# A change to a kernel

A Trainium2 kernel in raw Bass. Each change is traced through the code before it is run; then its result is given, and at the end why.

## The inputs

From the reference program:

~~~python
D_MODEL = 1024
BATCH = 1
SEQ = 512
DEPTH = 2
DEC_BATCH = 8
DEC_SEQ = 16
PAST_LEN = 128
CHUNK = 64
EPS = 1e-6
BRANCHES = 4
A_HEADS = 8
A_KV_HEADS = 2
A_GROUP = A_HEADS // A_KV_HEADS
A_HEAD_DIM = 64
WINDOW = 128
A_WIN_CHUNKS = WINDOW // CHUNK
A_SCALE = A_HEAD_DIM ** -0.5
N_BUCKETS = 32
MAX_DISTANCE = 128
POOL_WINDOWS = (2, 4, 8, 16)
POOL_GROUPS = 4
POOL_GROUP_DIM = 128
POOL_WIDTH = POOL_GROUPS * POOL_GROUP_DIM
POOL_HIST = max(POOL_WINDOWS) - 1
C_HEADS = 8
C_Q_RANK = 256
C_KV_RANK = 128
C_NOPE_DIM = 64
C_ROPE_DIM = 32
C_V_DIM = 64
C_SCALE = (C_NOPE_DIM + C_ROPE_DIM) ** -0.5
ROPE_BASE = 10000.0
Q_BLOCK = 128
CONV_WIDTH = 512
CONV_K = 31
D_FF = -(-8 * D_MODEL // (3 * 256)) * 256
IN_SIZES = (A_HEADS * A_HEAD_DIM, A_KV_HEADS * A_HEAD_DIM, A_KV_HEADS * A_HEAD_DIM, POOL_WIDTH,
            C_Q_RANK, C_KV_RANK, C_ROPE_DIM, 2 * CONV_WIDTH, BRANCHES * D_MODEL)
IN_COLS = sum(IN_SIZES)
kernel_name = 'hybrid_streaming_encoder_step'
~~~

The reference program's inputs, by name, type and shape:

~~~text
x_prompt: float32 [1, 512, 1024]
x_sample: float32 [8, 16, 1024]
cache_mla_ckv: float32 [2, 8, 128, 128]
cache_mla_kpe: float32 [2, 8, 128, 32]
cache_swa_k: float32 [2, 8, 128, 2, 64]
cache_swa_v: float32 [2, 8, 128, 2, 64]
state_pool: float32 [2, 8, 15, 512]
state_conv: float32 [2, 8, 30, 512]
norm_mix: float32 [2, 1024]
norm_ffn: float32 [2, 1024]
norm_final: float32 [1024]
w_in: float32 [2, 1024, 6816]
swa_sinks: float32 [2, 8]
rel_bias: float32 [32, 8]
w_o_a: float32 [2, 512, 1024]
w_pool: float32 [2, 4, 128, 128]
pool_scale: float32 [2, 512]
w_o_b: float32 [2, 512, 1024]
c_q_norm: float32 [2, 256]
w_uq: float32 [2, 256, 768]
c_kv_norm: float32 [2, 128]
w_uk: float32 [2, 128, 512]
w_uv: float32 [2, 128, 512]
w_o_c: float32 [2, 512, 1024]
conv_w: float32 [2, 31, 512]
conv_b: float32 [2, 512]
conv_ln_g: float32 [2, 512]
conv_ln_b: float32 [2, 512]
w_o_d: float32 [2, 512, 1024]
w_out: float32 [2, 1024, 1024]
w_ff_gate: float32 [2, 1024, 2816]
w_ff_up: float32 [2, 1024, 2816]
w_ff_down: float32 [2, 2816, 1024]
~~~

## The kernel

This version passes the check below. Parts that the changes do not touch are left out, as marked.

~~~python
import math
from contextlib import ExitStack
import concourse.bass as bass
import numpy as np
from concourse import mybir
F32 = mybir.dt.float32
F32R = mybir.dt.float32r
ACT = mybir.ActivationFunctionType
ALU = mybir.AluOpType
AX = mybir.AxisListType
P = 128
L = 2
DM = 1024
KT = DM // P
NP = 512
NB, NQ = 8, 16
NS = NB * NQ
T = NP + NS
# ... lines 19 to 28 left out
TAPS = 31
CH, PH = TAPS - 1, 15
# ... lines 31 to 34 left out
UW = DM
HW = UW // 2
RING = 5
RAW_UNITS = (4, 3)
UNIT_ORDER = (0, 1, 2, 3, 8, 9, 4, 5, 6, 7) + tuple(range(10, 22))
PLACE = {u: n for n, u in enumerate(UNIT_ORDER)}
BIG = float(2.0 ** 100)
V_GMIX, V_GFFN, V_CQN, V_CKVN, V_PSC, V_CB, V_LNG, V_LNB, V_CW, V_SNKP, V_SNKS, NVEC = (
    0, 8, 16, 18, 19, 23, 27, 31, 35, 159, 163, 164)
A_UNITS = 22
M_PAIRS = 4 * KT
CB = 4 * NH + NB
UNITS = A_UNITS + 2 * M_PAIRS + KT
# ... lines 48 to 101 left out
SPLIT_PAIRS = (2, 3, 4, 5, 6, 7)
# ... lines 103 to 112 left out
class Quad:
    def __init__(self, kind, n, index, nk, pair=None, out=None, pairs=None):
        self.kind, self.n, self.index, self.nk = kind, n, index, nk
        self.pair, self.out, self.pairs = pair, out, pairs
        self.g = self.units = 0
        self.before = self.after = None
def _ff_operands():
    ops, loads, quads, units = [], [], [], []
    pool = dve = 0
    def add(load, start, cols, by_pool, summed=None, quad=None):
# ... lines 123 to 130 left out
    def unit(tiles):
        loads.append(Load(tiles, 1))
        units.append(len(ops))
        first = min(4, (tiles + 1) // 2) if tiles < 6 else 4
        add(len(loads) - 1, 0, first * P, True)
        add(len(loads) - 1, first * P, (tiles - first) * P, True)
    def quad(q):
# ... lines 138 to 140 left out
        for i, (load, start, summed) in enumerate(((a, 0, None), (a + 1, HW, F_SUM3), (a, 0, F_SUM2), (a + 1, 0, None),
                                                   (a, HW, F_SUM1), (a + 1, 0, F_SUM4), (a + 1, HW, None))):
            add(load, start, cols, i in POOL_OPS[q.kind], summed, q)
# ... lines 144 to 146 left out
    last, units_since = None, len(units)
    for step in FF_FLOW:
        new = []
        if step[0] in ("gate", "up"):
            new.append(Quad(step[0], len(ops), q, 4, pair=step[1]))
            q += 1
        elif step[0] == "downs":
            for i in range(KT // 2):
                new.append(Quad("down", len(ops) + 7 * i, d, len(step[1]), out=i, pairs=step[1]))
# ... lines 156 to 160 left out
        for v in new:
            v.g, v.before, v.units = len(quads), last, units_since
            if last is not None and not units_since:
                last.after = v
            last, units_since = v, 0
# ... lines 166 to 169 left out
GATE_UP = {(v.pair, v.kind): v for v in FF_QUADS if v.kind != "down"}
DOWNS = {(v.pairs, v.out): v for v in FF_QUADS if v.kind == "down"}
# ... lines 172 to 175 left out
    def __init__(self, sem, per_layer, credit=0):
        self.sem, self.per, self.credit = sem, per_layer, credit
    def at(self, layer, k):
        return layer * self.per + (k + self.credit)
def encoder(nc, io):
    ctx = ExitStack()
    with ctx:
# ... lines 183 to 187 left out
        at = 0
        h_hi, at = sb("h_hi", [P, KT, T], F32R, at)
        h_lo, at = sb("h_lo", [P, KT, T], F32R, at)
        w_raw, w_hi, w_lo = [None] * 2, [None] * 2, [None] * 2
        raw, t_sum = [None] * 4, [None] * 4
        for s in range(2):
            w_raw[s], at = sb(f"w_raw{s}", [P, UW], F32, at)
            raw[s] = w_raw[s]
        for s in range(2):
            w_hi[s], at = sb(f"w_hi{s}", [P, UW], F32R, at)
            w_lo[s], at = sb(f"w_lo{s}", [P, UW], F32R, at)
            if s == 0:
                raw[2], _ = sb("w_raw2", [P, UW], F32, at - 2 * UW * 4)
                raw[3], _ = sb("w_raw3", [P, UW], F32, at - UW * 4)
            else:
                t_sum[F_SUM3], _ = sb("w_sum3", [P, HW], F32, at - 2 * UW * 4)
                t_sum[F_SUM2], _ = sb("w_sum2", [P, HW], F32, at - 2 * UW * 4 + HW * 4)
                t_sum[F_SUM4], _ = sb("w_sum4", [P, HW], F32, at - UW * 4)
        x, at = sb("x", [P, KT, T], F32, at)
        ident, at = sb("ident", [P, P], F32, at)
        ones, at = sb("ones", [P, P], F32, at)
        dup, at = sb("dup", [64, P], F32, at)
        cs, at = sb("cos_sin", [P, T], F32, at)
        bias_p_at = at
        bias_p, at = sb("bias_prompt", [P, 4, P], F32, at)
        bias_s, at = sb("bias_sample", [P, SKEYS], F32, at)
        vec, at = sb("vec", [P, NVEC], F32, at)
        gfin, at = sb("gain_final", [P, KT], F32, at)
        gmix, at = sb("gain_mix", [P, L * KT], F32, at)
        pinv, at = sb("pool_first", [P, 4, 16], F32, at)
        eps, at = sb("eps", [P, 1], F32, at)
        unused, at = sb("unused", [P, 1], F32, at)
        rcol, at = sb("rstd_tokens", [P, T // P], F32, at)
        sg, at = sb("gate", [P, T], F32, at)
        t2a, at = sb("prod0", [P, T], F32, at)
        t2b, at = sb("prod1", [P, T], F32, at)
        t2 = [t2a, t2b]
        sq_at = at
        sq0, at = sb("square0", [P, T], F32, at)
        sq1, at = sb("square1", [P, T], F32, at)
        sq = [sq0, sq1]
        rstd_at = at
        rstd, at = sb("rstd", [P, T], F32, at)
        ff_at = at
        wuq, at = sb("w_uq", [P, 2, NH * P], F32, at)
        wuk, at = sb("w_uk", [P, NH, P], F32, at)
        wuv, at = sb("w_uv", [P, NH * 64], F32, at)
        wpl_at = at
        wpl, at = sb("w_pool", [P, 4, P], F32, at)
        kTs_at = at
        kTs, at = sb("k_sample", [P, NB, SKEYS], F32, at)
        Vs_at = at
        Vs, at = sb("v_sample", [SKEYS, NB, P], F32, at)
        ccT, at = sb("ckv_cache_t", [P, NB, PAST], F32, at)
        cct, at = sb("ckv_cache_tok", [P, NB, P], F32, at)
        kpc, at = sb("kpe_cache", [P, NB, PAST], F32, at)
        ntk, at = sb("ckv_new_tok", [P, NB, P], F32, at)
# ... lines 245 to 248 left out
        cvs, oe = sb("conv_sample", [P, 4, NB, CH + NQ], F32, oe)
# ... lines 250 to 281 left out
        oTs, _ = sb("o_latent_sample", [P, NH, NS], F32, cq_at)
# ... lines 283 to 285 left out
        pw0p, pw1p, pws, pld = sq0, sq1, t2b, [t2a, sg]
        pw0s = pws[:, 0:NB * (PH + NQ)].rearrange("p (b t) -> p b t", b=NB)
        pw1s = pws[:, NB * (PH + NQ):2 * NB * (PH + NQ)].rearrange("p (b t) -> p b t", b=NB)
        S, PT = [sq0, sq1], [t2b, rstd]
# ... lines 290 to 318 left out
        gb, fb = [sg, t2a], [t2b, sq1]
# ... lines 320 to 349 left out
        def signal(name, per, credit=0):
            return Signal(sem(name), per, credit)
# ... lines 352 to 379 left out
        glu1 = sem("second_glu")
        hi_ready = signal("h_high", 3 * KT)
        h_ready = signal("h_split", 3 * KT, 1)
        vec_loaded = signal("vec_loaded", 16)
        bias_loaded = signal("bias_loaded", 16 * (2 + NH))
        wts_loaded = signal("small_weights_loaded", 64)
        cache_loaded = signal("caches_loaded", 80)
# ... lines 387 to 393 stand in the diff
        pool_step = signal("pool_step", 32)
        pooled = signal("pooled", 4)
        ckv_ready = signal("ckv_ready", 1)
        cq_ready = signal("cq_ready", 2)
        kpe_rot = signal("kpe_rotated", 1)
        pads = signal("pads_zeroed", 3)
        wukt_loaded = signal("w_uk_t_loaded", 16)
# ... lines 401 to 457 left out
        def pool_out_s(g):
            return pbs[:, g, :, :].rearrange("p b t -> p (b t)")[:, 0:NS]
        def window_out(t):
            return qT[:, 0:4 * NP].rearrange("p (n t q) -> p n t q", t=4, q=64)[:, :, t, :]
        def window_out_s(t):
            return oc[:, t * NS:(t + 1) * NS]
# ... lines 464 to 472 left out
        def heads(ap):
            return ap.rearrange("p (h q) -> p h q", q=NQ)
# ... lines 475 to 490 left out
        def block_count(pair, name, order):
            return len(order) * SPLIT_PAIRS.index(pair) + order.index(name) + 1
# ... lines 493 to 496 left out
        def read_unit(eng, l, u):
            eng.wait_ge(g_free[u % 2].sem, g_free[u % 2].at(l, 2 * (u // 2) + 2))
        @block.sync
        def _(eng):
# ... lines 501 to 509 left out
            for l in range(L):
# ... lines 511 to 514 left out
                eng.dma_start(vec[:, :], one("vec")).then_inc(vec_loaded.sem, 16)
                def unit(index, s, src, width):
                    eng.wait_ge(w_split.sem, w_split.at(l, index * 2 - 2))
# ... lines 518 to 520 left out
                for s in range(2 if l else 0):
                    unit(s, s, layer_of(io["ws_in"], l * A_UNITS + s), UW)
# ... lines 523 to 527 left out
                with eng.Fori(1, A_UNITS // 2) as i:
                    for s in range(2):
                        unit(i * 2 + s, s, layer_of(io["ws_in"], l * A_UNITS + i * 2 + s), UW)
# ... lines 531 to 535 left out
                read_unit(eng, l, 16)
                read_unit(eng, l, 17)
# ... lines 538 to 541 left out
                eng.dma_start(one("o_v_s")[:, :, PAST - NQ:PAST], heads(vT[:, NP:T])).then_inc(kv_out.sem, 16)
                eng.dma_start(one("o_k_s")[:, :, 0:PAST - NQ], one("k_full")[:, :, NQ:PAST]).then_inc(outs.sem, 16)
                eng.dma_start(one("o_v_s")[:, :, 0:PAST - NQ], one("v_full")[:, :, NQ:PAST]).then_inc(outs.sem, 16)
                with eng.Fori(0, KT // 2) as i:
                    for s in range(2):
                        unit(i * 2 + (A_UNITS + s), s, layer_of(io["ws_gate"], l * M_PAIRS + i * 2 + s), UW)
                with eng.Fori(0, KT // 2) as i:
                    for s in range(2):
                        unit(i * 2 + (A_UNITS + KT + s), s, layer_of(io["ws_proj"], l * M_PAIRS + i * 2 + s), 4 * P)
                def merge_units(first, last):
                    with eng.Fori(first, last) as i:
                        unit(i * 2 + A_UNITS, 0, layer_of(io["ws_gate"], l * M_PAIRS + i), UW)
                        unit(i * 2 + (A_UNITS + 1), 1, layer_of(io["ws_proj"], l * M_PAIRS + i), 4 * P)
# ... lines 555 to 558 left out
                with eng.Fori(0, KT // 2) as i:
                    for s in range(2):
                        unit(i * 2 + (A_UNITS + 2 * M_PAIRS + s), s,
                             layer_of(io["ws_out"], l * KT + i * 2 + s), UW)
                full, down, narrow = l * N_FULL, l * N_DOWN3, l * KT
                last = l * KT
                for r, load in enumerate(FF_LOADS):
# ... lines 566 to 574 left out
                    if width == UW:
# ... lines 576 to 582 left out
                    else:
                        dst, src, last = raw[r % 4][:, 0:width], layer_of(io["ws_fd"], last), last + 1
# ... lines 585 to 590 left out
        def _(eng):
            eng.sem_inc(w_split.sem, w_split.credit)
            eng.sem_inc(lo_pool.sem, lo_pool.credit)
            for l in range(L):
                def split(pair, s, width):
                    eng.wait_ge(w_loaded[s].sem, w_loaded[s].at(l, pair * 16 + 16))
                    for part, cols in enumerate(parts(width)):
                        done = unit_done if part else part_done
                        eng.wait_ge(done.sem, done.at(l, pair * 2 + (s - 1)))
                        eng.sem_inc(passed["pool"], 1)
                        eng.tensor_copy(w_hi[s][:, cols], w_raw[s][:, cols]).then_inc(w_high.sem, 1)
                        eng.wait_ge(w_high.sem, w_high.at(l, pair * 4 + (2 * s + part + 1)))
                        eng.tensor_tensor(w_lo[s][:, cols], w_raw[s][:, cols],
                                          w_hi[s][:, cols].bitcast(F32), ALU.subtract).then_inc(w_split.sem, 1)
                def pairs(first, count, w0, w1):
# ... lines 606 to 612 stand in the diff
                pairs(A_UNITS // 2 + M_PAIRS, KT // 2, UW, UW)
                for n, op in enumerate(FF_OPS):
                    if op.pool:
                        src, hi, lo = ff_operand(n)
                        eng.wait_ge(op_high.sem, op_high.at(l, n + 1))
                        eng.tensor_tensor(lo, src, hi.bitcast(F32), ALU.subtract).then_inc(lo_pool.sem, 1)
        @block.tensor
        def _(eng):
# ... lines 621 to 630 left out
            def product(l, unit, dst, s, k, kk, hi, lo, first=True, last=True):
# ... lines 632 to 634 left out
                for part, (w, r) in enumerate(((wh, hi), (wh, lo), (wl, hi))):
                    for hf, cols in halves:
                        mm = eng.matmul(dst[:, hf, 0:HALF], w, r[k][:, cols] if r in (xu_hi, xu_lo) else r[:, k, cols],
                                        start=first and k == 0 and part == 0,
                                        stop=last and k == kk - 1 and part == 2)
# ... lines 640 to 643 left out
            def products(l, unit, dst, s, kk, hi, lo, first=True, last=True, ready=None):
                for k in range(kk):
                    if ready:
                        ready(k)
                    product(l, unit, dst, s, k, kk, hi, lo, first, last)
# ... lines 649 to 654 left out
            def spread_factor(l, a):
                for g, first, last in spreads:
                    eng.wait_ge(spread_ready.sem, spread_ready.at(l, 2 * a + g + 1))
                    bank = fill(l, ("norm", a, g))
                    eng.matmul(bank[:, 0:(last - first) * P], ones[:, :], t2b[:, first * P:last * P],
# ... lines 660 to 664 left out
            for l in range(L):
# ... lines 666 to 686 left out
                with eng.Fori(3, A_UNITS // 2) as i:
# ... lines 688 to 690 left out
                def merge_tiles(n, first, last):
                    unit = n * 2 + A_UNITS
                    for t in range(first, last):
                        if t % KT == 0:
                            psum(t // KT, n + A_UNITS // 2)
# ... lines 696 to 703 left out
                def first_gate(m, first=0, last=KT):
                    if first == 0:
                        psum(m % 2, A_UNITS // 2 + m // 2)
                    for t in range(first, last):
                        product(l, A_UNITS + m, G[m % 2], m % 2, t, KT, h_hi, h_lo)
                def first_projection(m):
                    psum(m % 2, A_UNITS // 2 + KT // 2 + m // 2)
                    for t in range(4):
                        if m == 0:
                            eng.wait_ge(o_split.sem, o_split.at(l, t + 1))
                        product(l, A_UNITS + KT + m, G[m % 2], m % 2, t, 4, o_hi, o_lo)
# ... lines 715 to 728 left out
                def pool(g):
                    eng.wait_ge(pooled.sem, pooled.at(l, g + 1))
                    for hf, cols in halves:
                        bank = fill(l, ("pool", g, hf))
                        eng.matmul(bank[:, 0:HALF], wpl[:, g, :], pld[g % 2][:, cols], start=True, stop=True)\
                           .then_inc(side.sem, 1)
# ... lines 735 to 740 stand in the diff
                lnv = sq_tiles(0, 4)
                colsum("lnv", lnv, 0, 0)
                colsum("lnv", lnv, 1, 0)
                first_gate(1, 0, 2)
                colsum("lnv", lnv, 2, 0)
                first_gate(1, 2, 4)
# ... lines 747 to 781 left out
                read_unit(eng, l, 17)
# ... lines 783 to 837 left out
                read_unit(eng, l, 20)
                read_unit(eng, l, 21)
# ... lines 840 to 879 left out
                def sample_queries(h):
                    bank = fill(l, ("Cl", h))
                    eng.matmul(heads(bank[:, 0:NS]), wuk[:, h, :], qps[:, :, h, :], start=True, stop=True)\
# ... lines 883 to 1003 left out
                with eng.Fori(1, KT) as m:
                    unit = m * 2 + (A_UNITS + 6 * KT)
                    psum(0, m + (A_UNITS // 2 + 3 * KT))
                    products(l, unit, G[0], 0, KT, h_hi, h_lo)
                    psum(1, m + (A_UNITS // 2 + 3 * KT))
                    products(l, unit + 1, G[1], 1, 4, o_hi, o_lo)
                u0, p0 = A_UNITS + 2 * M_PAIRS, A_UNITS // 2 + M_PAIRS
# ... lines 1011 to 1013 left out
                def weights(n):
                    op = FF_OPS[n]
                    split = lo_pool if op.pool else lo_dve
                    eng.wait_ge(split.sem, split.at(l, op.count))
# ... lines 1018 to 1035 left out
                def block_product(v, i, dst, name, fresh):
                    tiles, wh, wl = weights(v.n + i)
                    for k in range(tiles):
                        if v.kind == "down":
                            hi, lo = f_hi[v.pairs[k], name][:, :], f_lo[v.pairs[k], name][:, :]
                            if v.out == 0:
                                eng.wait_ge(block_split.sem, block_split.at(l, block_count(v.pairs[k], name, LOWS)))
# ... lines 1043 to 1051 left out
                def quad(v):
# ... lines 1053 to 1055 left out
                    elif b.kind == "gate":
                        eng.wait_ge(gate_act.sem, gate_act.at(l, 2 * b.index + 1))
                    elif b.kind == "up":
                        eng.wait_ge(up_first.sem, up_first.at(l, b.index // 2 + 1))
                    else:
                        eng.wait_ge(x_add.sem, x_add.at(l, 6 * b.index + 3))
# ... lines 1062 to 1064 left out
                    elif b.kind == "down":
                        eng.wait_ge(x_add.sem, x_add.at(l, 6 * b.index + 1))
                    elif b.kind == "up":
                        eng.wait_ge(up_second.sem, up_second.at(l, b.index // 2 + 1))
                    else:
                        eng.wait_ge(p_sum.sem, p_sum.at(l, 2 * b.index + 1))
# ... lines 1071 to 1088 left out
                for step in FF_FLOW:
                    if step[0] in ("gate", "up"):
                        last = GATE_UP[step[1], step[0]]
                        quad(last)
# ... lines 1093 to 1095 left out
                    else:
                        first = step[1]
                        for m in range(KT):
                            if m == 2:
                                eng.wait_ge(up_first.sem, up_first.at(l, last.index // 2 + 1))
                                eng.wait_ge(ff_value.sem, ff_value.at(l, 2 * last.pair + 2))
                            if m == 1:
                                eng.wait_ge(p_copy.sem, p_copy.at(l, 5 * last.g + 4))
                                eng.wait_ge(up_second.sem, up_second.at(l, last.index // 2 + 1))
# ... lines 1105 to 1116 left out
        def _(eng):
# ... lines 1118 to 1132 left out
            def row_factor(l, a):
# ... lines 1134 to 1136 left out
                for g, first, last in spreads:
                    bank = filled(eng, l, ("norm", a, g))
                    eng.activation(rstd[:, first * P:last * P], bank[:, 0:(last - first) * P], ACT.Copy)\
# ... lines 1140 to 1163 left out
            for l in range(L):
# ... lines 1165 to 1168 left out
                eng.dma_start(cvs[:, :, :, :].rearrange("p g b t -> p (g b) t"), layer_of(io["conv_hist"], l))\
                   .then_inc(conv_hist.sem, 16)
                for k in range(KT):
                    h_high(l, k)
                if l:
                    read_unit(eng, l, 0)
# ... lines 1175 to 1193 left out
                read_unit(eng, l, 2)
                eng.activation(gate1, gate1, ACT.Sigmoid).then_inc(gate1_done.sem, 1)
                def pool_copy(i):
                    g, free = take(PLACE[8 + i])
                    eng.activation(pbp[:, i, PH:PH + HALF], g[:, 0, 0:HALF], ACT.Copy).then_inc(free, 1)
                    eng.activation(pbp[:, i, PH + HALF:PH + NP], g[:, 1, 0:PT1], ACT.Copy)
                    eng.activation(pbs[:, i, :, PH:PH + NQ], heads(g[:, 1, PT1:HALF]), ACT.Copy).then_inc(free, 1)
# ... lines 1201 to 1203 left out
                for i in range(2, 4):
                    g, free = take(PLACE[2 * i])
                    if i == 2:
                        eng.wait_ge(glu0.sem, glu0.at(l, 1))
                    else:
                        read_unit(eng, l, PLACE[2 * i - 1])
# ... lines 1210 to 1213 left out
                read_unit(eng, l, PLACE[7])
                out = lambda name: layer_of(io[name], l)
                eng.dma_start(out("o_conv_p"), cvp[:, :, NP:NP + CH]).then_inc(hist_out.sem, 16)
                eng.dma_start(out("o_conv_s"), cvs[:, :, :, :].rearrange("p g b t -> p (g b) t"))\
                   .then_inc(hist_out.sem, 16)
                read_unit(eng, l, 10)
                read_unit(eng, l, 11)
# ... lines 1221 to 1237 left out
                eng.activation(kTs[:, :, 64:SKEYS], heads(g[:, 1, PT1:HALF]), ACT.Copy).then_inc(free, 1)
                copy_unit(17, vT)
                for t in range(4):
# ... lines 1241 to 1246 left out
                    eng.activation(qs, heads(g[:, 1, PT1:HALF]), ACT.Copy).then_inc(free, 1)
                def merge_gate(n):
                    eng.wait_ge(unit_done.sem, unit_done.at(l, n * 2 + (A_UNITS + 1)))
                    eng.wait_ge(g_free[1].sem, g_free[1].at(l, n * 2 + A_UNITS))
                    for hf, cols in halves:
                        eng.activation(sg[:, cols], G[0][:, hf, 0:HALF], ACT.Sigmoid).then_inc(g_free[0].sem, 1)
                def branch_high(br, prompt, sample):
                    eng.wait_ge(unit_done.sem, unit_done.at(l, A_UNITS + 2 * KT * br))
                    for t in range(4):
                        eng.activation(as_part(br, o_hi[:, t, 0:NP]), prompt(t), ACT.Copy)
                        eng.activation(o_hi[:, t, NP:T], sample(t), ACT.Copy).then_inc(o_high.sem, 1)
                def first_gate(m):
                    eng.wait_ge(unit_done.sem, unit_done.at(l, A_UNITS + m + 1))
# ... lines 1260 to 1262 left out
                def pool(g):
                    gain = vec[:, V_PSC + g:V_PSC + g + 1]
# ... lines 1265 to 1286 left out
                read_unit(eng, l, 12)
                square(4, ckvT[:, :], 3)
                stds(l, lambda hf: ("lnv", hf), 4 * P)
                read_unit(eng, l, 14)
                read_unit(eng, l, 15)
# ... lines 1292 to 1294 left out
                for t in range(4):
                    eng.wait_ge(ln_scaled.sem, ln_scaled.at(l, t + 1))
                    eng.activation(y[:, t, :], y[:, t, :], ACT.Silu, bias=vec[:, V_LNB + t:V_LNB + t + 1])\
# ... lines 1298 to 1380 left out
                def sample_queries(h):
                    bank = filled(eng, l, ("Cl", h))
                    eng.activation(qls[:, :, h, :], heads(bank[:, 0:NS]), ACT.Copy).then_inc(freed(("Cl", h)), 1)
# ... lines 1384 to 1405 left out
                def s_out(b):
                    bank = filled(eng, l, ("Sv", b))
                    eng.activation(oTs[:, :, NQ * b:NQ * b + NQ], heads(bank[:, 0:P]), ACT.Copy)\
                       .then_inc(freed(("Sv", b)), 1)
                def prompt_high(t):
                    if t == 0:
                        evacuated(eng, l, ("Cv", NH - 2))
                        evacuated(eng, l, ("Cv", NH - 1))
                        eng.wait_ge(unit_done.sem, unit_done.at(l, A_UNITS + 2 * KT * BRANCH_C))
# ... lines 1415 to 1452 left out
                for k in range(KT):
                    x_added(k, A_UNITS // 2 + M_PAIRS)
                    square_x(l, 0, k)
                    eng.activation(hu_hi[:, k, :], x[:, k, :], ACT.Copy, scale=vec[:, V_GFFN + k:V_GFFN + k + 1])\
# ... lines 1457 to 1525 left out
                def quad(v):
                    n, b, gate = v.n, v.before, v.kind == "gate"
                    split = v.kind == "up" and v.pair in SPLIT_PAIRS
                    follows = b is not None and not v.units and b.kind == "up" and b.pair in SPLIT_PAIRS
                    def done(i):
                        eng.wait_ge(op_done.sem, op_done.at(l, n + i + 1))
                    done(0)
# ... lines 1533 to 1541 left out
                    done(1)
                    if b is not None and b.kind == "down":
                        eng.wait_ge(x_add.sem, x_add.at(l, 6 * b.index + 5))
                    elif b is not None and b.kind == "up":
                        eng.wait_ge(ff_value.sem, ff_value.at(l, 2 * b.pair + 1))
                    elif b is not None:
                        eng.wait_ge(p_sum.sem, p_sum.at(l, 2 * b.index + 2))
                    copied(QW, QZ)
                    cast(n + 6)
                    done(2)
                    if b is not None and b.kind == "down":
                        eng.wait_ge(x_add.sem, x_add.at(l, 6 * b.index + 6))
# ... lines 1554 to 1558 left out
                    done(3)
# ... lines 1560 to 1565 left out
                    done(4)
                    copied(QV, u4)
                    cast(n + 9)
                    if split:
                        block_high_made(v.pair, A11)
                    done(5)
                    if gate:
                        eng.wait_ge(p_sum.sem, p_sum.at(l, 2 * v.index + 1))
                        silu_block(gb[1][:, hi_half], gb[1][:, hi_half])
                    cast(n + 10)
                    if split:
                        block_high_made(v.pair, A22)
                    done(6)
                    if gate:
                        silu_block(QV, gb[1][:, lo_half])
                        eng.wait_ge(p_sum.sem, p_sum.at(l, 2 * v.index + 2))
                        silu_block(gb[0][:, hi_half], gb[0][:, hi_half])
                    cast(n + 11)
                    if split and v.after is None:
                        for name in (A12, S3, S1, S2, S4):
                            block_high_made(v.pair, name)
                    elif v.kind == "up" and not split:
# ... lines 1588 to 1590 left out
                for step in FF_FLOW:
                    if step[0] in ("gate", "up"):
                        quad(GATE_UP[step[1], step[0]])
                        continue
                    if step[0] == "downs":
                        for i in range(KT // 2):
                            quad(DOWNS[step[1], i])
                        continue
# ... lines 1599 to 1616 left out
        def _(eng):
# ... lines 1618 to 1631 left out
            def row_factor(l, a):
# ... lines 1633 to 1635 left out
                for g, first, last in spreads:
                    n = last - first
                    eng.tensor_tensor(t2b[:, first * P:last * P].rearrange("p (j t) -> p j t", j=n),
                                      ident[:, :].unsqueeze(1).to_broadcast([P, n, P]),
                                      rcol[:, first:last].unsqueeze(2).to_broadcast([P, n, P]), ALU.mult)\
# ... lines 1641 to 1647 left out
            def hu_low(l, k):
                eng.wait_ge(hi_ready.sem, hi_ready.at(l, 2 * KT + k + 1))
                eng.scalar_tensor_tensor(hu_lo[:, k, :], x[:, k, :], vec[:, V_GFFN + k:V_GFFN + k + 1],
# ... lines 1651 to 1655 left out
            def add_square(l, a, k):
# ... lines 1657 to 1661 left out
                eng.tensor_tensor(ssum[:, :], sq[0][:, :] if k == 1 else ssum[:, :], sq[k % 2][:, :], ALU.add)\
# ... lines 1663 to 1666 left out
            for k in range(1, KT):
# ... lines 1668 to 1670 left out
                eng.tensor_tensor(ssum[:, :], first_sq[0][:, :] if k == 1 else ssum[:, :], first_sq[k][:, :], ALU.add)\
                   .then_inc(sq_added.sem, 1)
            for l in range(L):
# ... lines 1674 to 1679 left out
                for k in range(KT):
# ... lines 1681 to 1687 left out
                    if l == 0:
                        if k == 0:
                            first_out(1, value0)
                        elif k == 1:
                            read_unit(eng, l, 0)
# ... lines 1693 to 1705 left out
                eng.wait_ge(vec_loaded.sem, vec_loaded.at(l, 16))
# ... lines 1707 to 1709 left out
                def glu(i):
                    if i == 0:
                        read_unit(eng, l, 1)
                        eng.wait_ge(gate0.sem, gate0.at(l, 1))
                        eng.wait_ge(conv_hist.sem, conv_hist.at(l, 16))
                        eng.tensor_tensor(cvp[:, 0, CH:CH + NP], sg[:, 0:NP], value0[:, 0:NP], ALU.mult)
                        eng.tensor_tensor(cvs[:, 0, :, CH:CH + NQ], heads(sg[:, NP:T]), heads(value0[:, NP:T]), ALU.mult)\
                           .then_inc(glu0.sem, 1)
                        return
                    if i == 1:
                        eng.wait_ge(gate1_done.sem, gate1_done.at(l, 1))
                        if l == 0:
                            read_unit(eng, l, 3)
                            eng.tensor_tensor(cvp[:, 1, CH:CH + NP], gate1[:, 0:NP], value1[:, 0:NP], ALU.mult)
                            eng.tensor_tensor(cvs[:, 1, :, CH:CH + NQ], heads(gate1[:, NP:T]), heads(value1[:, NP:T]),
                                              ALU.mult).then_inc(glu1, 1)
                            return
                    eng.wait_ge(unit_done.sem, unit_done.at(l, PLACE[2 * i + 1] + 1))
                    read_unit(eng, l, PLACE[2 * i])
                    g, gate = G[1], gate1 if i == 1 else sg
                    eng.tensor_tensor(cvp[:, i, CH:CH + HALF], gate[:, 0:HALF], g[:, 0, 0:HALF], ALU.mult)\
                       .then_inc(g_free[1].sem, 1)
                    eng.tensor_tensor(cvp[:, i, CH + HALF:CH + NP], gate[:, HALF:NP], g[:, 1, 0:PT1], ALU.mult)
                    eng.tensor_tensor(cvs[:, i, :, CH:CH + NQ], heads(gate[:, NP:T]), heads(g[:, 1, PT1:HALF]), ALU.mult)\
                       .then_inc(g_free[1].sem, 1)
# ... lines 1735 to 1743 stand in the diff
                        else:
# ... lines 1745 to 1751 stand in the diff
                                    eng.wait_ge(glu1, 1)
                                elif i:
                                    read_unit(eng, l, PLACE[2 * i + 1])
# ... lines 1755 to 1768 stand in the diff
                        ins = eng.scalar_tensor_tensor(dst, src, w, acc, ALU.mult, ALU.add)
                        if not sample:
                            ins.then_inc(freed(("conv", i)), 1)
                        elif i == 3:
                            ins.then_inc(freed("convs"), 1)
# ... lines 1774 to 1780 stand in the diff
                        eng.memset(pbp[:, :, 0:PH], 0.0).then_inc(hist_zeroed.sem, 1)
                        eng.memset(ntk[:, :, :], 0.0).then_inc(pads.sem, 1)
                        eng.memset(kT[64:128, 0, :], 0.0).then_inc(pads.sem, 1)
                        eng.memset(kT[0:64, 1, :], 0.0).then_inc(pads.sem, 1)
                for u in range(8, 12):
                    read_unit(eng, l, PLACE[u])
                eng.wait_ge(hist_zeroed.sem, hist_zeroed.at(l, 2))
                eng.wait_ge(pool_hist.sem, pool_hist.at(l, 16))
                def pool(g):
                    step = sum(2 * (k + 1) + 3 for k in range(g))
                    src, res = (pbp[:, g, :], pbs[:, g, :, :]), pld[g % 2]
                    for lev in range(g + 1):
# ... lines 1793 to 1796 left out
                        eng.tensor_tensor(dst[0][:, first:PH + NP], src[0][:, first:PH + NP], src[0][:, first - sh:PH + NP - sh],
                                          ALU.add).then_inc(pool_step.sem, 1)
                        eng.tensor_tensor(dst[1][:, :, first:], src[1][:, :, first:],
                                          src[1][:, :, first - sh:PH + NQ - sh], ALU.add).then_inc(pool_step.sem, 1)
# ... lines 1801 to 1808 left out
                    eng.scalar_tensor_tensor(heads(res[:, NP:T]), src[1][:, :, PH:PH + NQ], w, pbs[:, g, :, PH:PH + NQ],
                                             ALU.mult, ALU.subtract).then_inc(pool_step.sem, 1)
                    step += 2
                    eng.wait_ge(pool_step.sem, pool_step.at(l, step))
                    eng.tensor_tensor(res[:, 0:16], src[0][:, PH:PH + 16], pinv[:, g, :], ALU.mult)\
                       .then_inc(pool_step.sem, 1)
                    step += 1
                    eng.wait_ge(pool_step.sem, pool_step.at(l, step))
                    eng.tensor_tensor(res[:, 0:16], res[:, 0:16], pbp[:, g, PH:PH + 16], ALU.subtract)\
                       .then_inc(pooled.sem, 1)
                pool(0)
                pool(1)
                for t in range(4):
                    for hf, cols in halves:
                        bank = filled(eng, l, ("lnm", hf))
                        ins = eng.scalar_tensor_tensor(y[:, t, cols], bank[:, 0:HALF], -1.0 / (4 * P), y[:, t, cols],
                                                       ALU.mult, ALU.add)
                        if t == 3:
                            ins.then_inc(freed(("lnm", hf)), 1)
                        elif hf:
                            ins.then_inc(ln_centred.sem, 1)
                read_unit(eng, l, 13)
                eng.tensor_tensor(kper[:, :], kper[:, :], cs[0:64, :], ALU.mult).then_inc(kpe_rot.sem, 1)
                scaled(l, 1, lambda hf: ("lnv", hf))
                for t in range(4):
                    eng.scalar_tensor_tensor(y[:, t, :], y[:, t, :], vec[:, V_LNG + t:V_LNG + t + 1], rstd[:, :],
                                             ALU.mult, ALU.mult).then_inc(ln_scaled.sem, 1)
                def branch_low(br, prompt, sample):
                    for t in range(4):
# ... lines 1838 to 1840 left out
                        eng.tensor_tensor(o_lo[:, t, NP:T], sample(t), o_hi[:, t, NP:T].bitcast(F32), ALU.subtract)\
                           .then_inc(o_split.sem, 1)
                def merge(n, m):
                    eng.wait_ge(unit_done.sem, unit_done.at(l, n * 2 + (A_UNITS + 2)))
                    eng.wait_ge(g_free[0].sem, g_free[0].at(l, n * 2 + (A_UNITS + 2)))
                    eng.wait_ge(merged.sem, merged.at(l, n))
                    acc = macc[:, bass.ds(m, 1), :].rearrange("p a t -> p (a t)")
# ... lines 1848 to 1850 left out
                    eng.wait_ge(g_free[1].sem, g_free[1].at(l, n * 2 + (A_UNITS + 2)))
                    eng.tensor_tensor(acc, acc, t2[0][:, :], ALU.add).then_inc(merged.sem, 1)
# ... lines 1853 to 1857 left out
                eng.scalar_tensor_tensor(ckvT[:, :], ckvT[:, :], vec[:, V_CKVN:V_CKVN + 1], rstd[:, :],
                                         ALU.mult, ALU.mult).then_inc(ckv_ready.sem, 1)
                scaled(l, 3, lambda hf: ("cqn", hf))
                for t in range(2):
                    eng.scalar_tensor_tensor(cq[:, t, :], cq[:, t, :], vec[:, V_CQN + t:V_CQN + t + 1], rstd[:, :],
# ... lines 1863 to 1865 left out
                def first_merge(m):
                    eng.wait_ge(unit_done.sem, unit_done.at(l, A_UNITS + KT + m + 1))
# ... lines 1868 to 1870 left out
                    eng.wait_ge(g_free[m % 2].sem, g_free[m % 2].at(l, 2 * (A_UNITS // 2 + KT // 2 + m // 2) + 2))
                    eng.sem_inc(merged.sem, 1)
                def a_front(j):
# ... lines 1874 to 1876 left out
                    if j < 8:
                        bias, scale = bias_p[:, :, P - w:P], A_SCALE
                        sink = vec[:, V_SNKP:V_SNKP + 4]
                    else:
                        bias, scale = bias_s[:, :].unsqueeze(1).to_broadcast([P, 4, w]), A_SCALE
                        sink = vec[:, V_SNKS:V_SNKS + 1].to_broadcast([P, 4])
                    k = 6 * j
                    mx, sd = stat(j, 0), stat(j, 4)
                    eng.scalar_tensor_tensor(s, bank, scale, bias, ALU.mult, ALU.add).then_inc(freed(("As", j)), 1)
# ... lines 1886 to 1897 left out
                def a_back(j):
# ... lines 1899 to 1902 left out
                    eng.tensor_reduce(dn, s, AX.X, ALU.add).then_inc(a_step.sem, 1)
                    eng.wait_ge(a_step.sem, a_step.at(l, bk(j) + 1))
                    eng.wait_ge(a_esink.sem, a_esink.at(l, j + 1))
                    eng.tensor_tensor(dn, dn, es, ALU.add).then_inc(a_step.sem, 1)
# ... lines 1907 to 1953 left out
                def queries(h, hf):
# ... lines 1955 to 1960 left out
                    eng.tensor_tensor(qps[:, :, h, :], heads(bank[:, PT1:HALF]), heads(cs[:, NP:T]), ALU.mult)\
# ... lines 1962 to 1993 left out
                def add_to_x(unit, m):
                    eng.wait_ge(unit_done.sem, unit_done.at(l, unit + 1))
                    for hf, cols in halves:
                        eng.tensor_tensor(x[:, m, cols], G[m % 2][:, hf, 0:HALF], x[:, m, cols], ALU.add)\
                           .then_inc(g_free[m % 2].sem, 1)
                for m in range(KT):
                    eng.wait_ge(x_back[m // 4].sem, x_back[m // 4].at(l, 16))
                    add_to_x(A_UNITS + 2 * M_PAIRS + m, m)
# ... lines 2002 to 2006 left out
                def weight_sums(v, fourth):
# ... lines 2008 to 2027 left out
                    eng.tensor_tensor(t2_, t3, b11, ALU.add).then_inc(t_made.sem, 1)
# ... lines 2029 to 2057 left out
                def act_block(dst, k0, cols):
                    for k in range(4):
                        eng.scalar_tensor_tensor(dst[:, k, :], x[:, k0 + k, cols],
                                                 vec[:, V_GFFN + k0 + k:V_GFFN + k0 + k + 1], rstd[:, cols],
# ... lines 2062 to 2078 left out
                act_sum(af[S1][:, :, :], late[:, :, :], af[A22][:, :, :], ALU.add, 13)
# ... lines 2080 to 2100 left out
                def summed(src, other, dst):
                    eng.tensor_tensor(dst, src, other, ALU.add).then_inc(p_sum.sem, 1)
                def block_summed(pair, name):
# ... lines 2104 to 2108 left out
                    elif name == S1:
                        eng.wait_ge(up_second.sem, up_second.at(l, pair - PLAIN + 1))
                        left, right, op = fb[0][:, hi_half], fb[1][:, hi_half], ALU.add
# ... lines 2112 to 2133 left out
                def quad(v):
                    n, q, pair, up, b = v.n, v.index, v.pair, v.kind == "up", v.before
                    split = up and pair in SPLIT_PAIRS
                    follows = b is not None and not v.units and b.kind == "up" and b.pair in SPLIT_PAIRS
                    def done(i):
# ... lines 2139 to 2151 left out
                    if up:
                        done(3)
# ... lines 2154 to 2172 left out
                    if split:
                        block_low(pair, A11)
                    done(5)
                    summed(QZ, u2, QZ if up else gb[0][:, hi_half])
                    if up:
# ... lines 2178 to 2180 left out
                        done(6)
# ... lines 2182 to 2186 left out
                    if split:
# ... lines 2188 to 2196 left out
                def down_quad(v):
                    n, m, d = v.n, 2 * v.out, v.index
                    def added(src, tile, cols):
                        eng.tensor_tensor(x[:, tile, cols], src, x[:, tile, cols], ALU.add).then_inc(x_add.sem, 1)
                    def copied(k):
                        eng.wait_ge(p_copy.sem, p_copy.at(l, 5 * v.g + k))
                    def done(i):
# ... lines 2204 to 2211 left out
                    done(3)
# ... lines 2213 to 2218 left out
                    done(5)
# ... lines 2220 to 2222 left out
                    done(6)
                    added(QV, m + 1, lo_half)
                def add_down(u, m):
                    eng.wait_ge(op_done.sem, op_done.at(l, FF_UNITS[u] + 2))
                    for hf, cols in halves:
                        eng.tensor_tensor(x[:, m, cols], ff_bank(u)[hf], x[:, m, cols], ALU.add)\
                           .then_inc(g_free[u % 2].sem, 1)
                u = 4 * PLAIN
                for step in FF_FLOW:
                    if step[0] in ("gate", "up"):
                        quad(GATE_UP[step[1], step[0]])
                        continue
                    if step[0] == "downs":
                        for i in range(KT // 2):
                            down_quad(DOWNS[step[1], i])
                        continue
# ... lines 2239 to 2280 left out
def lay_out(d):
# ... lines 2282 to 2301 left out
    order = (3, 1, 0, 2)
# ... lines 2303 to 2307 left out
    def down_block(pairs, block, m):
        return cat([down_t[:, m, :, P * (2 * p + block):P * (2 * p + block + 1)] for p in pairs], 2)
    ff = [t[:, j] for j in range(2 * PLAIN) for t in (gate_t, up_t)]
    fs, fq, fd = [], [], []
    for step in FF_FLOW:
        if step[0] in ("gate", "up"):
# ... lines 2314 to 2326 left out
    vec = cat([cols(d["norm_mix"]), cols(d["norm_ffn"]), cols(d["c_q_norm"]), cols(d["c_kv_norm"]),
               cols(d["pool_scale"]), cols(d["conv_b"]), cols(d["conv_ln_g"]), cols(d["conv_ln_b"]),
               d["conv_w"].reshape(L, TAPS, 4, P).transpose(0, 3, 2, 1).reshape(L, P, 4 * TAPS),
               snk_p, np.repeat(snk, NQ, axis=1)[:, :, None]], 2)
    xs = cat([d["x_prompt"].reshape(NP, DM), d["x_sample"].reshape(NS, DM)], 0)
# ... lines 2332 to 2337 left out
    out = {
        "x": xs.reshape(T, KT, P).transpose(2, 1, 0),
        "ws_in": np.stack([u[n] for n in UNIT_ORDER], 1).reshape(L * A_UNITS, P, UW),
        "ws_gate": cat([tiles(gate[:, :, DM * g:DM * g + DM]) for g in order], 1).reshape(L * M_PAIRS, P, UW),
        "ws_proj": cat([tiles(p) for p in proj], 1).reshape(L * M_PAIRS, P, 4 * P),
        "ws_out": tiles(d["w_out"]).reshape(L * KT, P, UW),
        "ws_ff": np.stack(ff, 1).reshape(L * N_FULL, P, UW),
# ... lines 2345 to 2352 left out
        "vec": vec,
# ... lines 2354 to 2360 left out
        "conv_hist": room(d["state_conv"].reshape(L, NB, CH, 4, P).transpose(0, 4, 3, 1, 2)),
# ... lines 2362 to 2369 left out
def kernel(**inputs):
# ... lines 2371 to 2374 left out
    io = {k: nc.dram_tensor(f"in_{k}", v.shape, F32, kind="ExternalInput").ap() for k, v in arrays.items()}
    for k, shape in OUTPUTS.items():
        io[k] = nc.dram_tensor(k, shape, F32, kind="ExternalOutput").ap()
    io["rel_scr"] = nc.dram_tensor("rel_scr", (NH, CHUNK, RELW), F32, kind="Internal").ap()
    io["x_park"] = nc.dram_tensor("x_park", (P, KT, T), F32, kind="Internal").ap()
# ... lines 2380 to 2394 left out
~~~

## The check

Each version is built for the chip and then run in the instruction-level simulator with its race detector on. The run must end, and the outputs must be finite and agree with the reference within bounds. A version can fail by a data race, a semaphore race, a deadlock, NaN or inf, wrong values, a read of memory that it has not written, or a refusal by the build. The simulator fills memory that was never written with NaN and refuses most reads of bytes that still belong to an earlier tile. The race detector takes semaphore waits and drains, with what follows from them, as order. Queue order serves between TensorE's matmuls and transposes, except in the row-tile case below; on another engine it does not order a compute instruction's write after an earlier compute instruction's read, whatever the distance. It also counts as data races, when nothing orders them, two engines on one PSUM bank and 32-partition quadrant, reads included; two matmuls from different row tiles of one tiling mode into one bank and quadrant; and two Pool instructions in which different Q7 cores both read or both write the same 16 partitions, the cores being counted from each operand's start partition. A wait on an engine's compute instruction covers its earlier compute instructions. Most reads of SBUF or PSUM bytes last written under another tensor's name are refused, padding included.

## Change 1, to the kernel above

~~~diff
--- before.py
+++ after.py
@@ -387,7 +387,8 @@
         conv_hist = signal("conv_hist_loaded", 16)
         pool_hist = signal("pool_hist_loaded", 16)
         hist_zeroed = signal("hist_zeroed", 2)
-        conv_step = signal("conv_step", 8 * (TAPS - 1))
+        conv_step = signal("conv_step", 7 * (TAPS - 1))
+        conv_pool = signal("conv_step_gpsimd", 2 * TAPS - 1)
         ln_centred = signal("ln_centred", 3)
         ln_scaled = signal("ln_scaled", 4)
         silu_done = signal("ln_silu", 4)
@@ -606,7 +607,27 @@
                     with eng.Fori(0, count) as i:
                         split(i + first, 0, w0)
                         split(i + first, 1, w1)
-                pairs(0, A_UNITS // 2, UW, UW)
+                pairs(0, 5, UW, UW)
+                def sample_taps(first, last):
+                    acc, term = heads(y[:, 2, NP:T]), heads(sq1[:, 0:NS])
+                    for tap in range(first, min(last, TAPS)):
+                        src = cvs[:, 2, :, tap:tap + NQ]
+                        w = vec[:, V_CW + TAPS * 2 + tap:V_CW + TAPS * 2 + tap + 1]
+                        if tap == 0:
+                            eng.wait_ge(conv_hist.sem, conv_hist.at(l, 16))
+                            eng.wait_ge(vec_loaded.sem, vec_loaded.at(l, 16))
+                            read_unit(eng, l, PLACE[5])
+                            eng.tensor_scalar(acc, src, w, vec[:, V_CB + 2:V_CB + 3], ALU.mult, ALU.add)\
+                               .then_inc(conv_pool.sem, 1)
+                            continue
+                        eng.wait_ge(conv_pool.sem, conv_pool.at(l, 2 * tap - 1))
+                        eng.tensor_scalar(term, src, w, None, ALU.mult).then_inc(conv_pool.sem, 1)
+                        eng.wait_ge(conv_pool.sem, conv_pool.at(l, 2 * tap))
+                        eng.tensor_tensor(acc, acc, term, ALU.add).then_inc(conv_pool.sem, 1)
+                for pair in range(5, A_UNITS // 2):
+                    for s in range(2):
+                        split(pair, s, UW)
+                        sample_taps(6 * (pair - 5) + 3 * s, 6 * (pair - 5) + 3 * s + 3)
                 pairs(A_UNITS // 2, KT // 2, UW, UW)
                 pairs(A_UNITS // 2 + KT // 2, KT // 2, 4 * P, 4 * P)
                 pairs(A_UNITS // 2 + KT, M_PAIRS - KT, UW, 4 * P)
@@ -735,6 +756,7 @@
                 first_gate(0, 0, 2)
                 evacuated(eng, l, ("conv", 3))
                 evacuated(eng, l, "convs")
+                eng.wait_ge(conv_pool.sem, conv_pool.at(l, 2 * TAPS - 1))
                 for n in range(4):
                     colsum("lnm", [y[:, t, :] for t in range(4)], n)
                 first_gate(0, 2, KT)
@@ -1735,9 +1757,11 @@
                 def refill(l, name):
                     _, bank, k = BANK[name]
                     eng.wait_ge(b_free[bank].sem, b_free[bank].at(l, k))
+                order = [(i, tap, sample) for i in range(2) for tap in range(TAPS) for sample in range(2)]
+                order += [op for tap in range(TAPS) for op in ((2, tap, 0), (3, tap, 0), (3, tap, 1))]
+                steps = [op for op in order if op[1] < TAPS - 1]
                 def conv(first, last):
-                    for n in range(first, last):
-                        i, tap, sample = n // (2 * TAPS), n % (2 * TAPS) // 2, n % 2
+                    for i, tap, sample in order[first:last]:
                         if sample:
                             acc, src = heads(B[5][:, NS * i:NS * i + NS]), cvs[:, i, :, tap:tap + NQ]
                             dst = heads(y[:, i, NP:T])
@@ -1745,7 +1769,6 @@
                             acc, src = B[6 + i % 2][:, 0:NP], cvp[:, i, tap:tap + NP]
                             dst = y[:, i, 0:NP]
                         w = vec[:, V_CW + TAPS * i + tap:V_CW + TAPS * i + tap + 1]
-                        step = 2 * (TAPS - 1) * i + 2 * tap + sample
                         if tap == 0:
                             if not sample:
                                 if i == 1 and l == 0:
@@ -1755,14 +1778,14 @@
                                 else:
                                     eng.wait_ge(glu0.sem, glu0.at(l, 1))
                                 refill(l, ("conv", i))
-                            if n == 0:
+                            if (i, sample) == (0, 0):
                                 eng.wait_ge(hist_zeroed.sem, hist_zeroed.at(l, 1))
                                 eng.wait_ge(conv_hist.sem, conv_hist.at(l, 16))
                                 refill(l, "convs")
                             eng.tensor_scalar(acc, src, w, vec[:, V_CB + i:V_CB + i + 1], ALU.mult, ALU.add)\
                                .then_inc(conv_step.sem, 1)
                             continue
-                        eng.wait_ge(conv_step.sem, conv_step.at(l, step - 1))
+                        eng.wait_ge(conv_step.sem, conv_step.at(l, steps.index((i, tap - 1, sample)) + 1))
                         if tap < TAPS - 1:
                             eng.scalar_tensor_tensor(acc, src, w, acc, ALU.mult, ALU.add).then_inc(conv_step.sem, 1)
                             continue
@@ -1774,7 +1797,7 @@
                 done = 0
                 for i in range(4):
                     glu(i)
-                    last = done + (6, 30, 24)[i] if i < 3 else 8 * TAPS
+                    last = done + (6, 30, 24)[i] if i < 3 else 7 * TAPS
                     conv(done, last)
                     done = last
                     if i == 1:
~~~

### Trace

1. Hunks in order.
 - Signals: `conv_step` goes from 240 to 7*30 = 210 per layer, and `conv_pool` is new at 2*31-1 = 61.
 - Pool block: `pairs(0, A_UNITS // 2, ...)` becomes `pairs(0, 5, ...)` plus an unrolled loop over pairs 5 to 10. After each split, that loop runs up to three sample taps of group 2. It touches `cvs[:, 2]`, `vec`, `y[:, 2, NP:T]` and `sq1[:, 0:NS]`.
 - Tensor block: one added wait for `conv_pool` 61 before the "lnm" column sums.
 - Vector block: `order` and `steps` lists replace the index arithmetic, (2, tap, 1) is dropped, groups 2 and 3 interleave, and the last bound is 7*TAPS = 217.

2. `conv_pool` count. Tap 0 increments to 1. Tap 1 waits for 1, the multiply brings 2, the add waits for 2 and brings 3. Tap 15 waits for 29, brings 30, then 31. Tap 30 waits for 59, brings 60, then 61. The total is 1 + 2*30 = 61, equal to the declared count. In layer 1 tap 0 has no wait on its own semaphore, but it only adds. The counts agree.

3. Tap ranges. Pair 5 gives 0..2 after s=0 and 3..5 after s=1. Pair 7 gives 12..14 and 15..17. Pair 10, s=0 gives `range(30, 31)`, and s=1 gives `range(33, 31)`, which is empty. Each of the 31 taps runs once.

4. Does the Vector list keep its count and waits? Groups 0 and 1 have 2*31*2 = 124 entries, and groups 2 and 3 have 31*3 = 93, so 217 in all. Removing the seven final-tap entries leaves 210 increments. The first accumulating entry (0, 1, 0) waits for `steps.index((0,0,0)) + 1` = 1. Entry (3, 1, 1) waits for its tap 0: 120 earlier steps plus position 3 gives 123. The last, (3, 30, 1), waits for `steps.index((3, 29, 1)) + 1` = 210. Each chain waits for its own predecessor.

5. Does interleaving groups 2 and 3 collide in PSUM? They accumulate in `B[6]` and `B[7]`, while the group 3 samples use `B[5]` columns 384 to 511. All are touched by Vector here, and each refill occurs at tap 0. The old schedule stops at 6, 36 and 60 all lie within group 0, whose entries run to 61. Thus `glu(1)`, `glu(2)` and `glu(3)` all precede the entries that need them. "convs" is released at (3, 30, 1), the last entry. No collision is visible.

6. Are the Pool inputs ready at tap 0? `PLACE[5]` is 7, so `read_unit` waits for `g_free[1]` at 2*3+2 = 8. Group 2's `glu` gives the second increment of that unit on the write of `cvs[:, 2, :, CH:CH + NQ]`, so all the new samples are written. The history comes under `conv_hist` 16, and weights and bias under `vec_loaded` 16. The operands are SBUF only, fp32, on all 128 partitions, with each Q7 core on its own slice. The skill's warning about consecutive Pool instructions concerns partitions written by another core, which does not occur, and completion waits are present as well.

7. Can the new Pool waits hang? Unit 7 was split in pair 3, before the loop. `glu(2)` on Vector needs units 6 and 7 and earlier group 0 taps, none of which wait on `conv_pool`. Tensor's wait for 61 stands after `first_gate(0, 0, 2)`, whose unit 22 is split after pair 10. All taps come earlier on Pool. There is no cycle.

8. Who reads `y[:, 2, NP:T]`? Tensor reads it in the "lnm" `colsum`, now behind `conv_pool` 61. Vector centres `y` only after `filled(... ("lnm", hf))`, which follows that matmul. Earlier tenants of those bytes, if any, are in left-out lines. `glu(2)`'s increment at least covers all earlier Vector work. The accumulator closes as far as printed.

9. Who else touches `sq1[:, 0:NS]` while it serves as `term`? The aliases read `pw0p, pw1p, pws, pld = sq0, sq1, t2b, [t2a, sg]`. So `pw1p` is the same tensor as `sq1`, and it is scratch for the moving-window sums in Vector's `pool(g)`. `pool(0)` has one level, and `pool(1)` runs `for lev in range(g + 1)`, so two. The second level reads `src[0][..., first - sh:...]`, shifted, and needs a destination other than the first level's. The line choosing `dst` is left out, but only `pw0p` and `pw1p` are set up for prompt sums, so two levels use both. The write covers columns `first` to PH+NP = 527, with `first` small within the 15 columns of history. Columns from about 15 to 127 then overlap `term`.

10. Is Vector's `pool(1)` ordered after the Pool taps? Before `pool(0)` Vector runs `read_unit(eng, l, PLACE[u])` for u = 8 to 11, which are places 4, 5, 10 and 11. The last needs `g_free[1]` at 12, hence unit 11's matmul, hence Pool's split at pair 5, s=1. On Pool's queue that split comes after taps 0..2 and before taps 3..5. So Vector's window sums may start with taps 3 to 30 still to come. `hist_zeroed` and `pool_hist` say nothing about Pool taps.

11. Could another wait cover them? The only printed wait for `conv_pool` outside Pool is Tensor's, ahead of "lnm", and Vector consumes "lnm" after `pool(0)` and `pool(1)`. Left-out lines 1793 to 1796 cannot hold a wait on `conv_pool`, since the signal is new and the diff adds none there. Indirect order through Pool's last tap would need the split of unit 21 or later, yet Vector waits even for unit 13 only after `pool(1)`.

12. The opposite direction: do Pool's later taps wait for Vector's `pool(1)`? Tap 3 writes `term` after the split of unit 11 and a wait on `conv_pool` 5. Neither depends on Vector having finished windows that themselves need unit 11's product. Hence tap 3's write and read of `sq1` and Vector's write of `pw1p` have no order either way. Separate engine streams synchronise only through semaphores.

13. Consequences and remaining places. If the timings overlap, `term` or the second window level can be overwritten, changing the convolution or pooled sums. The detector works from waits, so the unordered pair counts even when the values survive. Reuse of `cvs` in the next layer lies behind Tensor's wait for 61 and the work that follows it.

14. Weighing: counts, ranges, inputs, PSUM and progress all close. The scratch choice does not: Pool's `term` in `sq1` is unordered against Vector's `pw1p` writes in `pool(1)` in each layer. Wrong values are possible but depend on timing, while the missing order holds on every schedule. The one reservation is the unseen `dst` line, constrained strongly by the alias names and the two levels. The forecast is a data race on `sq1`.

Verdict before the run: it fails with a data race (chance of passing: 6 in 100).

### Result

The version failed with a data race.

~~~text
RaceCondition: Single-core race (core 0)
WRITE(square1_80) without proper synchronization with prior op READ(square1_80) which is Pool instruction #155, but this WRITE is only synchronized with Pool instructions through #63.
Prior Instruction I-1458 :  PL TensorTensor wait:S[conv_step_gpsimd]>=60 out=[dt.float32@conv_out_92_set+1792:[[2560, 128], [1, 128]]] in=[dt.float32@conv_out_92_set+1792:[[2560, 128], [1, 128]], dt.float32@square1_80_set:[[640, 128], [1, 128]]] op=AluOpType.add  update:S[conv_step_gpsimd]++1
Current Instruction I-21622 : DVE TensorTensor wait:S[pool_step]>=7 out=[dt.float32@square1_80_set+3:[[640, 128], [1, 524]]] in=[dt.float32@square0_79_set+3:[[640, 128], [1, 524]], dt.float32@square0_79_set+1:[[640, 128], [1, 524]]] op=AluOpType.add  update:S[pool_step]++1
~~~

## Trying a fix

Steps 9 to 12 found this. The DVE write of 524 columns at `square1_80+3` is the second window level of `pool(1)` into `pw1p`; the Pool read is the tap 30 add, waiting for `conv_step_gpsimd` 60, in `sq1[:, 0:NS]`. Vector is ordered only through Pool #63, not #155.

~~~diff
--- before.py
+++ after.py
@@ -610,5 +610,5 @@
                 pairs(0, 5, UW, UW)
                 def sample_taps(first, last):
-                    acc, term = heads(y[:, 2, NP:T]), heads(sq1[:, 0:NS])
+                    acc, term = heads(y[:, 2, NP:T]), heads(t2b[:, NP:T])
                     for tap in range(first, min(last, TAPS)):
                         src = cvs[:, 2, :, tap:tap + NQ]
~~~

The window scratch `pws` uses only columns 0 to 495 of `t2b`, since 2 * 8 * 31 is 496; `term` takes 512 to 639. Earlier norm reads of `t2b` precede the unit products Pool awaits, and later uses likely follow "lnm", hence the wait for 61. No wait or count changes, so no deadlock is added. The main risks are a left-out use of the `t2b` tail and a later fault that the first race hid. Chance of passing: 83 in 100.

The patched version passed the check.

The patched version passed, so the race on `sq1` is gone and no later fault shows in the check; it was not run on a chip. The patch cures the fault: `term` now lies in columns 512 to 639 of `t2b`, beside the 496 that `pws` uses. No wait is added and no part of the change is given up. That earlier and later uses of `t2b` stay clear rested partly on left-out lines.

## Why change 1 failed

The deciding rule is the checker's: two engines that touch the same bytes, at least one of them writing, need a semaphore wait between them. The Trainium skill's overview agrees: engines run in parallel, and unsynchronised access to the same memory is a real hazard.

Before the change all sample taps ran on Vector with their sums in `B[5]`, so Pool never touched `sq1` there.

On a chip. A chip could overwrite `term` between its multiply and its add; this is not run.

The trace in hindsight. The forecast was right, by the true cause. Steps 9 to 12 decided it: alias, levels, Vector's last wait before `pool(1)`, and the absent wait on Pool's taps.

Step 9 is false in "Columns from about 15 to 127": the write starts at column 3, so the overlap is 3 to 127.

These numbers stand on recount: 61 and 210 increments, 217 entries, waits of 8 and 12, and taps 3 to 30 left after the split of unit 11.

Step 9 inferred the destination from the aliases and the two levels, because the line that chooses it is left out; the message settles it. Step 8 left earlier tenants of `y` open. The patched version shows that nothing there fails the check.

To carry over. When work moves to another engine and takes a shared scratch tensor, list every alias of that tensor. For each user in the same stretch whose bytes overlap, at least one side writing, find the order. A user that comes after needs a wait that covers the new engine's last access to those bytes, not merely an earlier instruction of its queue. Where the user comes before, the new engine's first access needs an order after it. Otherwise give the work bytes that no user in that stretch touches.
